# A change to a kernel

A Trainium2 kernel in raw Bass. Each change is traced through the code before it is run; then its result is given, and at the end why.

## The inputs

From the reference program:

~~~python
D_MODEL = 1024
BATCH = 1
SEQ = 512
DEPTH = 1
DEC_BATCH = 8
DEC_SEQ = 1
PAST_LEN = 2048
PAGE_SIZE = 128
MLA_HEADS = 8
D_NOPE = 128
D_ROPE = 64
D_QK = D_NOPE + D_ROPE
D_V = 128
D_LATENT = 512
ROPE_THETA = 10000.0
Q_BLOCK = 128
D_INNER = 2 * D_MODEL
SSM_HEADDIM = 64
SSM_HEADS = D_INNER // SSM_HEADDIM
SSM_GROUPS = 4
D_STATE = 128
CONV_W = 4
CONV_DIM = D_INNER + 2 * SSM_GROUPS * D_STATE
SSD_CHUNK = 128
PEER_HEADS = 8
N_KEYS = 128
N_EXPERTS = N_KEYS * N_KEYS
D_KEY = 256
PEER_TOPK = 16
TOK_BLOCK = 128
N_ADA = 6
EPS = 1e-6
IN_SPLITS = (MLA_HEADS * D_QK, D_LATENT, D_ROPE, D_INNER, CONV_DIM, SSM_HEADS, D_MODEL, D_MODEL)
IN_DIM = sum(IN_SPLITS)
IN_OFFSETS = tuple(int(v) for v in np.cumsum(IN_SPLITS)[:-1])
kernel_name = "hybrid_mla_ssd_peer_adaln_step"
~~~

## The kernel

This version passes the check below. Parts that the changes do not touch are left out, as marked.

~~~python
from contextlib import ExitStack, contextmanager
import numpy as np
import concourse.bass as bass
from concourse import mybir
F32 = mybir.dt.float32
I32 = mybir.dt.int32
F32R = mybir.dt.float32r
U32 = mybir.dt.uint32
ALU = mybir.AluOpType
ACT = mybir.ActivationFunctionType
X = mybir.AxisListType.X
P = 128
D = 1024
KD = D // P
TP = 512
TS = 8
T = TP + TS
TT = TP // P
H = 8
NOPE, ROPE, DV, LAT = 128, 64, 128, 512
DQK = NOPE + ROPE
KL = LAT // P
PAST, PAGE = 2048, 128
NT = PAST // PAGE
DI, HD, SH, G, N = 2048, 64, 32, 4, 128
KI = DI // P
CD = DI + 2 * G * N
KC = CD // P
CW = 4
PH, NK, DK, TK = 8, 128, 256, 16
SL = PH * TK
IN = H * DQK + LAT + ROPE + DI + CD + SH + 2 * D
EPS = 1e-6
HALF = T // 2
NEG = -1e30
C_Q, C_CKV, C_KPE, C_Z, C_XBC, C_DT, C_GA, C_GB = 0, 12, 16, 17, 33, 57, 58, 66
class Chain:
    def __init__(self, eng, sem):
        self.eng, self.sem, self.n = eng, sem, 0
# ... lines 40 to 43 left out
class Mem:
    def __init__(self, nc, ctx, tag):
        self.nc, self.ctx, self.tag = nc, ctx, tag
    def sb(self, name, shape, dt=F32):
        return self.ctx.enter_context(self.nc.sbuf_tensor(f"{self.tag}_{name}", shape, dt))
    def ps(self, name, shape, dt=F32):
        return self.ctx.enter_context(self.nc.psum_tensor(f"{self.tag}_{name}", shape, dt))
    def sem(self, name):
        return self.nc.alloc_semaphore(f"{self.tag}_{name}")
@contextmanager
def own_semaphores(nc):
    before = nc.snapshot_sems()
# ... lines 56 to 74 left out
    pool.affine_select(out=K["last"][:, :], in_=K["last"][:, :], compare_op=ALU.not_equal, fill=1.0,
                       base=-TS, pattern=[[0, P]], channel_multiplier=1)
# ... lines 77 to 88 stand in the diff
        at, n, b = self.columns[j], len(self.w), j % 2
        if j >= n:
            sp.wait_ge(self.multiplied, j + 1 - n)
        sp.dma_start(self.w[j % n], self.A["w_ada"].rearrange("l (k p) n -> p (l k) n", p=P)[:, :, at:at + self.group]).then_inc(self.w_in[j % n], 16)
        if j >= 2:
            sp.wait_ge(self.added, j - 1)
        sp.dma_start(self.bias[:, b, :], self.A["b_ada"][:, at:at + self.group].to_broadcast([TS + 1, self.group])).then_inc(self.bias_in[b], 16)
    def multiply(self, pe, j, ps):
        n = len(self.w)
        pe.wait_ge(self.w_in[j % n], 16 * (j // n + 1))
        if j >= self.banks:
            pe.wait_ge(self.copied, j + 1 - self.banks)
        for k in range(KD):
            q = k % 4
            last = pe.matmul(ps[WIDE * q:WIDE * q + WIDE, :], self.cT[:, k, :], self.w[j % n][:, k, :], start=(k < 4), stop=(k >= 4), skip_group_check=True)
        last.then_inc(self.multiplied, 1)
    def copy(self, act, j, ps):
        act.wait_ge(self.multiplied, j + 1)
        if j >= 2:
            act.wait_ge(self.summed, j - 1)
        act.activation(self.quarters[:, j % 2, :], ps, ACT.Copy).then_inc(self.copied, 1)
    def total(self, pe, j, ps):
        pe.wait_ge(self.copied, j + 1)
        if j >= self.banks:
            pe.wait_ge(self.added, j + 1 - self.banks)
        pe.matmul(ps[0:TS + 1, :], self.K["sum4"][:, :], self.quarters[:, j % 2, :], start=True, stop=True).then_inc(self.summed, 1)
    def add(self, dve, j, ps, out):
        dve.wait_ge(self.summed, j + 1)
        dve.wait_ge(self.bias_in[j % 2], 16 * (j // 2 + 1))
        dve.tensor_tensor(out, ps[0:TS + 1, :], self.bias[:, j % 2, :], ALU.add).then_inc(self.added, 1)
def conditioned(nc, A, K, S, h_hi, h_lo, ahead, W, ps, psP, spare, held):
    with ExitStack() as ctx:
        m = Mem(nc, ctx, "ada")
        ROWS = TS + 2
# ... lines 123 to 126 left out
        squares, gain = (m.sb("squares", [P, D]), W.w[:, 1].rearrange("p k n -> p (k n)")), m.sb("gain", [P, KD])
        ss, ms, rms, rstd = (m.sb(n, [P, TT + 1]) for n in ("ss", "ms", "rms", "rstd"))
        mul, add, root_table = m.sb("mul", [P, KD, TS + 1]), m.sb("add", [P, KD, TS + 1]), m.sb("root_table", [P, 1])
        psT, psM = m.ps("psT", [P, 2 * KD, ROWS]), m.ps("psM", [P, KD, TS + 1])
        turned_row = lambda j, i: (psM if j % 2 == 0 else psT[:, KD:2 * KD, 0:TS + 1])[:, 4 * (j // 2) + i, :]
        psA, psB, psX = ps[:, 0], ps[:, 1], psP[:, :, :].rearrange("p c (k n) -> p c k n", k=4)
        c_in, x_in, ahead_in = m.sem("c_in"), m.sem("x_in"), m.sem("ahead_in")
# ... lines 134 to 144 left out
        ada = AdaWeights(nc, m, A, K, [D, 0, D + ADA_GROUP, ADA_GROUP], 2, ADA_GROUP, [spare])
# ... lines 146 to 173 left out
        def _(pe):
            def multiply(j):
                ada.multiply(pe, j, psA[:, j % 2, :])
# ... lines 177 to 337 left out
def lower(dve, hi, lo, x, hi_made, lo_made, value):
    dve.wait_ge(hi_made, value)
    dve.tensor_tensor(lo, x, hi.bitcast(F32), ALU.subtract).then_inc(lo_made, 1)
def products(pe, out, w_parts, x_parts, first, last):
    (w_hi, w_lo), (x_hi, x_lo) = w_parts, x_parts
    pe.matmul(out, w_hi, x_hi, start=first, stop=False)
# ... lines 344 to 352 stand in the diff
        for c in range(first, min(end, len(self.chunks))):
            if c >= 2:
                sp.wait_ge(self.lowered, c - 1)
            of = self.chunks[c]
            if isinstance(of, tuple):
                for j in range(2):
                    sp.dma_start(self.w[:, c % 2, :, j * ROPE:(j + 1) * ROPE], of[j]).then_inc(self.halves_in, 16)
            else:
                sp.dma_start(self.w[:, c % 2], of).then_inc(self.w_in[c % 2], 16)
    def round(self, pool, c):
        if c < len(self.chunks):
            if isinstance(self.chunks[c], tuple):
                pool.wait_ge(self.halves_in, 32)
            else:
                pool.wait_ge(self.w_in[c % 2], 16 * sum(not isinstance(of, tuple) for of in self.chunks[c % 2:c + 1:2]))
            if c >= 4:
                pool.wait_ge(self.multiplied, c - 3)
            pool.tensor_copy(self.hi[:, c % 4], self.w[:, c % 2]).then_inc(self.rounded, 1)
    def lower(self, dve, c):
        if c < len(self.chunks):
            lower(dve, self.hi[:, c % 4], self.lo[:, c % 4], self.w[:, c % 2], self.rounded, self.lowered, c + 1)
    def product(self, pe, out, c, h_hi, h_lo):
        pe.wait_ge(self.lowered, c + 1)
        for k in range(KD):
            for s in range(2):
                cols = slice(s * HALF, (s + 1) * HALF)
                last = products(pe, out[:, s, 0:HALF], (self.hi[:, c % 4, k, :], self.lo[:, c % 4, k, :]),
                                (h_hi[:, k, cols], h_lo[:, k, cols]), k == 0, k == KD - 1)
        last.then_inc(self.multiplied, 1)
# ... lines 382 to 384 left out
class Steps:
    def __init__(self, eng, sem, n, turn):
        self.eng, self.sem, self.size, self.base, self.n = eng, sem, n, turn * n, 0
# ... lines 388 to 392 left out
        assert self.n == self.size, self.n
QO = (3, 0, 1, 2)
# ... lines 395 to 400 stand in the diff
        spaced = lambda at: self.v_space[:, at:at + KL * T].rearrange("p (k t) -> p k t", k=KL)
        self.raw, self.sq = spaced(0), spaced(KL * T)
        self.kpeT, self.kpe_sw = n.sb("kpeT", [ROPE, T]), n.sb("kpe_sw", [ROPE, T])
        self.cos, self.sin = n.sb("cos", [P, T]), n.sb("sin", [P, T])
        self.g_ckv = n.sb("g_ckv", [P, KL])
        self.gq_n, self.gk_n, self.gq_r, self.gk_r = (n.sb(k, [P, 1]) for k in ("gq_n", "gk_n", "gq_r", "gk_r"))
        self.sums, self.sums_in = shared[:, :].rearrange("p (h t) -> p h t", h=SH), [n.sem(f"sums_in{q}") for q in range(4)]
        self.w_uk, self.w_uv_space = shared[:, :].rearrange("p (k n) -> p k n", k=KL), n.sb("w_uv", [P, KL * H * DV])
        self.w_uv = self.w_uv_space[:, :].rearrange("p (k n) -> p k n", k=KL)
        self.q_n, self.q_r = n.sb("q_n", [P, H, T]), n.sb("q_r", [P, H // 2, TP])
        self.tok_space = n.sb("tok", [P, 3 * H * NOPE])
        self.q_sw = self.tok_space[:, 0:H // 2 * TP].rearrange("p (i t) -> p i t", i=H // 2)
        self.y_rstd = n.sb("y_rstd", [P, 2, HALF])
        self.qs_r, self.qs_sw = n.sb("qs_r", [ROPE, H, TS]), n.sb("qs_sw", [ROPE, H, TS])
        self.k_n_space, self.k_r_space = n.sb("k_n", [P, H * TP]), n.sb("k_r", [P, H // 2 * TP])
        self.ckv_in, self.rope_in, self.gains_in, self.w_uk_in, self.q_in, self.qs_in, self.q_r_in, self.w_uv_in, self.g_ssm_in, self.raw_sq = (
            n.sem(k) for k in ("ckv_in", "rope_in", "gains_in", "w_uk_in", "q_in", "qs_in", "q_r_in", "w_uv_in", "g_ssm_in", "raw_sq"))
    def load_latents(self, sp, A, proj):
        sp.dma_start(self.raw, proj[C_CKV:C_CKV + KL].rearrange("c p t -> p c t")).then_inc(self.ckv_in, 16)
# ... lines 420 to 423 left out
    def load_rope(self, sp, A, proj):
        half = ROPE // 2
        sp.dma_start(self.kpeT[:, :], proj[C_KPE, 0:ROPE, :]).then_inc(self.rope_in, 16)
        sp.dma_start(self.kpe_sw[0:half, :], proj[C_KPE, half:ROPE, :]).then_inc(self.rope_in, 16)
        sp.dma_start(self.kpe_sw[half:ROPE, :], proj[C_KPE, 0:half, :]).then_inc(self.rope_in, 16)
# ... lines 429 to 431 left out
    def load_queries(self, sp, A, proj):
        half = ROPE // 2
# ... lines 434 to 436 left out
        for e in range(2):
            at = e * ROPE
            sp.dma_start(self.q_r[at:at + ROPE], pairs[e, NOPE:DQK, :, 0:TP]).then_inc(self.q_r_in, 16)
            sp.dma_start(self.q_sw[at:at + half], pairs[e, NOPE + half:DQK, :, 0:TP]).then_inc(self.q_r_in, 16)
            sp.dma_start(self.q_sw[at + half:at + ROPE], pairs[e, NOPE:NOPE + half, :, 0:TP]).then_inc(self.q_r_in, 16)
        sp.dma_start(self.w_uv, A["w_uv"].rearrange("l (k p) h d -> p (l k) (h d)", p=P)).then_inc(self.w_uv_in, 16)
    def load_samples(self, sp, A, proj):
        half = ROPE // 2
        heads = proj.rearrange("c p t -> (c p) t")[0:H * DQK].rearrange("(h r) t -> r h t", h=H)
        sp.dma_start(self.qs_r[:], heads[NOPE:DQK, :, TP:T]).then_inc(self.qs_in, 16)
        sp.dma_start(self.qs_sw[0:half], heads[NOPE + half:DQK, :, TP:T]).then_inc(self.qs_in, 16)
        sp.dma_start(self.qs_sw[half:ROPE], heads[NOPE:NOPE + half, :, TP:T]).then_inc(self.qs_in, 16)
        column = lambda ap: ap.rearrange("(p a) -> p a", a=1)
        for n, r, g in ((self.gq_n, self.gq_r, A["g_q"]), (self.gk_n, self.gk_r, A["g_k"])):
# ... lines 451 to 460 stand in the diff
        kpe_tok, kpe_sq, kss = m.sb("kpe_tok", [P, NTL, ROPE]), m.sb("kpe_sq", [P, ROPE]), m.sb("kss", [P, NTL])
        by_token = m.sb("by_token", [P, 2, LAT])
# ... lines 463 to 469 stand in the diff
        v = I.v_space[:, 0:TT * H * DV].rearrange("p (t n) -> p t n", t=TT)
        q_sum, q_wide = v[:, 2, 0:TP], v[:, 3, :].rearrange("p (j n) -> p j n", j=2)
# ... lines 472 to 486 left out
        (keyed, key_squared, k_rooted, k_meaned, k_scaled, valued, v_copied, c_turned, c_copied, k_turned, k_copied, new_scored, newed) = (m.sem(n) for n in (
            "keyed", "key_squared", "k_rooted", "k_meaned", "k_scaled", "valued", "v_copied", "c_turned", "c_copied", "k_turned", "k_copied",
            "new_scored", "newed"))
        scored, shifted, exped, shared, p_turned, p_copied, weighed, kept = (m.sem(n) for n in (
# ... lines 491 to 495 left out
        halves = lambda ap: ap.rearrange("p (s t) -> p s t", s=2)
        @block.sync
        def _(sp):
            I.load_queries(sp, A, proj)
            sp.wait_ge(kpe_copied, 2)
            sp.dma_start(outs["kpe_p"][0, 0].rearrange("(t p) d -> p t d", p=P), kpe_tok[:, 0:TT, :]).then_inc(kpe_stored, 16)
            sp.dma_start(outs["kpe_s"][0, :, 0, :], kpe_tok[0:TS, TT, :]).then_inc(kpe_stored, 16)
            for t in range(TT):
                sp.wait_ge(c_copied, t + 1)
                sp.dma_start(outs["ckv_p"][0, 0, t * P:(t + 1) * P, :], by_token[:, t % 2, :]).then_inc(stored[t % 2], 16)
            sp.wait_ge(c_copied, NTL)
            sp.dma_start(outs["ckv_s"][0, :, 0, :], L["ckv_new"][:, :]).then_inc(kpe_stored, 16)
# ... lines 508 to 513 stand in the diff
            I.load_samples(pool, A, proj)
            pool.memset(select[:, :, :], 0.0).then_inc(zeroed, 1)
# ... lines 516 to 528 left out
        def _(pe):
# ... lines 530 to 535 left out
            def keys(t):
# ... lines 537 to 688 left out
        def _(act):
# ... lines 690 to 692 left out
            def squares(t):
# ... lines 694 to 782 left out
        def _(dve):
            then = Chain(dve, chain)
            wide = lambda ap, k: ap.unsqueeze(2).to_broadcast([ap.shape[0], ap.shape[1], k])
# ... lines 786 to 816 left out
                    then(dve.tensor_tensor(bank[q][:, w - P:w], bank[q][:, w - P:w], K["bias"][:, :], ALU.add))
# ... lines 818 to 896 left out
LAST = CW - 1 + TS
# ... lines 898 to 905 left out
def convolution(nc, A, K, S, W, FIRST, h_hi, h_lo, proj, outs, psP, ps):
    with ExitStack() as ctx:
# ... lines 908 to 911 left out
        rows_out = m.sb("rows_out", [LAST, 2, 512])
# ... lines 913 to 957 left out
        def _(act):
# ... lines 959 to 961 left out
            for c in range(KC + 1):
                if c < KC:
# ... lines 964 to 971 left out
                    act.activation(y[:, s, 0:TP], raw[:, s, 0:TP], ACT.Identity, scale=params[:, c, NR:NR + 1],
                                   bias=params[:, c, b0:b0 + 1])
# ... lines 974 to 1019 left out
def prompt_scan(nc, A, K, S, W, FIRST, h_hi, h_lo, proj, acs_dram, outs, shared, I, ps):
# ... lines 1021 to 1023 left out
    with ExitStack() as ctx:
# ... lines 1025 to 1053 left out
        gated, squared, paired, paired_last = m.sem("gated"), m.sem("squared"), m.sem("paired"), m.sem("paired_last")
# ... lines 1055 to 1059 left out
        TOKENS, CB, Y, GROWTH, USES = 0, 5, 6, 10, 14
# ... lines 1061 to 1163 left out
        def _(act):
# ... lines 1165 to 1171 left out
            def squares(first, end):
# ... lines 1173 to 1209 left out
        def _(dve):
# ... lines 1211 to 1221 left out
            for c in range(TT):
# ... lines 1223 to 1272 left out
                for g in range(G):
                    dve.wait_ge(grown, 4 * c + g + 1)
                    part, new = state[:, g * 512:(g + 1) * 512], bank_of(c, GROWTH + g)[:, :]
# ... lines 1276 to 1287 left out
def sample_scan(nc, A, K, S, W, FIRST, h_hi, h_lo, proj, acs_dram, outs, I, ps):
    ORDER = 9
    with ExitStack() as ctx:
# ... lines 1291 to 1297 left out
        bias, a_log = m.sb("bias", [SH, 1]), m.sb("a_log", [SH, 1])
# ... lines 1299 to 1303 left out
        NR_ = 2 * TS + 1
        rates_in, rates, dtx = m.sb("rates_in", [SH, NR_]), m.sb("rates", [P, KI, NR_]), m.sb("dtx", [P, KI, TS])
        y = m.sb("y", [P, KI, TS])
        psS, psB = m.ps("psS", [P, KI, NR_]), m.ps("psB", [P, 2, 512])
        wide = m.sb("wide", [P, 2 * G, P])
# ... lines 1309 to 1402 left out
        def _(dve):
# ... lines 1404 to 1441 left out
            for b in range(TS):
                at = {seq: c for c, seq in sequence_at.items()}[b]
                dve.tensor_copy(wide[:, :, :], S["x"][:, XB:XB + 2 * G, TP + b:TP + b + 1].to_broadcast([P, 2 * G, P])).then_inc(widened, 1)
# ... lines 1445 to 1463 left out
            lower_to(len(CHUNKS) + 2)
            then(dve.tensor_tensor(dtx[:, :, :], S["x"][:, 0:KI, TP:], S["skip"][:, :].rearrange("p (k a) -> p k a", a=1).to_broadcast([P, KI, TS]), ALU.mult))
# ... lines 1466 to 1501 stand in the diff
                W.round(pool, c)
        @block.tensor
        def _(pe):
            def branch(c, outs, first, ks):
                pe.wait_ge(W.lowered, c + 1)
                for k in range(KD):
                    if c < 3:
                        pe.wait_ge(lowered, KD * c + k + 1)
                    for out, cols in outs:
# ... lines 1511 to 1530 stand in the diff
                at = 2 * D + GROUP * j
                act.wait_ge(ada.added, j + 1)
                act.dma_start(ada_dram[:, at:at + GROUP], rows_out[:, j % 2, :]).then_inc(rows_stored[j % 2], 16)
            def copy_row(j):
                ada.copy(act, j, psC[:, 0:GROUP])
                if j >= 2:
                    store_row(j - 2)
# ... lines 1538 to 1554 stand in the diff
        def _(dve):
            def add_row(j):
                if j >= 2:
                    dve.wait_ge(rows_stored[j % 2], 16 * (j // 2))
                ada.add(dve, j, psD[0:TS + 1, 0:GROUP], rows_out[:, j % 2, :])
            def split_x(first, end):
                for n, k in enumerate(ORDER[first:end]):
                    at = slice(0, width(k))
                    lower(dve, x_hi[:, k, at], x_lo[:, k, at], x[:, k, at], rounded, lowered, first + n + 1)
            for c in range(3):
# ... lines 1565 to 1590 stand in the diff
PAGE_LAG = 5
PACED = 12
# ... lines 1593 to 1598 left out
QW = H
WX = QW + H * NOPE + QW
# ... lines 1601 to 1609 left out
def search_part(dve, find, found, exped, chosen, i, p, s, ids):
    s2, v, at, cand, cand2, best, j, part, hot, picked, count = (find[k] for k in (
        "s2", "v", "at", "cand", "cand2", "best", "j", "part", "hot", "picked", "count"))
    flat = lambda tile: tile[:, :, :].rearrange("p a b -> p (a b)")
    wide = [P, 2, TK, TK]
# ... lines 1615 to 1643 left out
    elif p == 9:
        dve.tensor_scalar(part[:, 0, :], j[:, :], 4, None, ALU.logical_shift_right)
        dve.tensor_scalar(part[:, 1, :], j[:, :], TK - 1, None, ALU.bitwise_and).then_inc(found, 1)
    elif p == 10:
        dve.tensor_tensor(hot[:, :, :, :], part[:, :, :].unsqueeze(3).to_broadcast(wide),
                          count[:, :].unsqueeze(1).unsqueeze(1).to_broadcast(wide), ALU.is_equal).then_inc(found, 1)
    elif p == 11:
        dve.tensor_tensor(hot[:, :, :, :], hot[:, :, :, :], at[:, :, :].unsqueeze(2).to_broadcast(wide), ALU.mult).then_inc(found, 1)
    elif p == 12:
        dve.tensor_reduce(picked[:, :, :], hot[:, :, :, :], X, ALU.add).then_inc(found, 1)
    else:
        dve.scalar_tensor_tensor(ids, picked[:, 0, :], float(NK), picked[:, 1, :], ALU.mult, ALU.add).then_inc(chosen, 1)
def experts(nc, A, K, L, parts, shared, D_, outs):
    with ExitStack() as ctx:
        m = Mem(nc, ctx, "mix")
        h2, gate2 = m.sb("h2", [P, 2, D]), m.sb("gate2", [P, D])
        ids, gate = m.sb("ids", [P, TT, SL], I32), m.sb("gate", [P, TT, SL])
        dots, coef = m.sb("dots", [P, 2, SL]), m.sb("coef", [P, 2, SL])
# ... lines 1662 to 1678 left out
        coef_s, coefs = m.sb("coef_s", [P, EXTRA]), m.sb("coefs", [P, EXTRA, TS])
        flat2 = lambda ap: ap.rearrange("p a b n -> p (a b n)")
# ... lines 1681 to 1693 stand in the diff
            ckv, kpe = e.sb("ckv", [P, NPG - SHARED, LAT]), e.sb("kpe", [P, NPG, ROPE])
            ckv_shared = shared[:, :].rearrange("p (r c) -> p r c", r=SHARED)
            ckvT, kpeT = e.sb("ckvT", [P, 2, KL, P]), e.sb("kpeT", [2 * ROPE, 2, P])
            wx = e.sb("wx", [P, KL, WX])
        e = Mem(nc, ctx, "smp")
        w_a, w_out_lo = e.sb("w_a", [P, H, D]), e.sb("w_out", [P, KD // 2, D])
        w_out_hi = shared[:, :].rearrange("p (k d) -> p k d", k=KD // 2)
        STEP = P + TS
        q_wide = e.sb("q_wide", [P, 2, PH, STEP])
        quarters = (o_raw, e.sb("quarter", [P, 512]))
        w_uv = flat2(sc[:, 0:16]).rearrange("p (k n) -> p k n", k=KL)
# ... lines 1705 to 1716 left out
        keys_s = shared[:, 0:2048].rearrange("p (s h n) -> p s h n", s=2, h=PH)
        keysT_s = shared[:, 2048:4096].rearrange("p (j n) -> p j n", j=2 * PH)
        pair = [m.ps(f"pair{b}", [P, 2, 512]) for b in range(4)]
        bank = [pair[b // 2][:, b % 2, :] for b in range(8)]
# ... lines 1721 to 1727 stand in the diff
        squared2, rooted2, chain = S("squared2"), S("rooted2"), S("chain")
        normed, h2_turned, h2_copied, h2_stored = S("normed"), S("h2_turned"), S("h2_copied"), S("h2_stored")
# ... lines 1730 to 1743 left out
        (uv_in, a_in, out_in, gate1_in, scale_in, shift_in, muls_made, x1s_in, wqs_in, keyss_in, gate2s_in) = (S(n) for n in (
            "uv_in", "a_in", "out_in", "gate1_in", "scale_in", "shift_in", "muls_made", "x1s_in", "wqs_in", "keyss_in", "gate2s_in"))
# ... lines 1746 to 1753 left out
        wide = lambda name: A[name].rearrange("l (k p) n -> p (l k) n", p=P)
        heads = lambda name: A[name].rearrange("l (k p) h d -> p (l k) (h d)", p=P)
        key_rows = [A[name].rearrange("l h n d -> n (l h) d") for name in ("peer_keys1", "peer_keys2")]
        ada_row = lambda i: D_["ada"][TS:TS + 1, i * D:(i + 1) * D].to_broadcast([P, D])
        ada_s = lambda i: D_["ada"][0:TS, i * D:(i + 1) * D]
        score_of = lambda unit: sc[:, unit]
        page_rows = lambda r: ckv[:, r, :] if r < NPG - SHARED else ckv_shared[:, r - (NPG - SHARED), :]
        ring = lambda g: (g + NPG - SHARED) % NPG
        rope_rows = lambda g: o_raw[:, g * ROPE:(g + 1) * ROPE] if g < SHARED else kpe[:, ring(g), :]
        rope_pair = lambda g: o_raw[:, g * ROPE:(g + 2) * ROPE] if g < SHARED else kpe[:, ring(g):ring(g) + 2, :].rearrange("p r c -> p (r c)")
        latent = lambda b: raw[:, b % 2, :, 2:4, :] if b % 2 == 0 else raw[:, b % 2, :, 0:4:3, :]
# ... lines 1765 to 1771 stand in the diff
        scores_before = [sum(len(g) for g in score_groups[:n]) for n in range(len(steps) + 1)]
        scores_ready = {(t, h): scores_before[n] + i + 1 for n, (h, _) in enumerate(steps) for i, ts in enumerate(score_groups[n]) for t in ts}
        score_rows = sc[:, :, :, :].rearrange("p (t h) s n -> p t h s n", t=TT)
        page_slot = [FIRST_PAGE + g * PAGE_SPAN // PAGES for g in range(PAGES)]
        page_at = {x: g for g, x in enumerate(page_slot)}
# ... lines 1777 to 1801 left out
        RESIDUAL_AT, NORM_AT = {2: 6, 3: 11}, {1: 1, 2: 8, 3: 13}
        SAMPLE_SEARCH = max(TAIL + 37, STEPS * (UNITS - 2) + STEPS // 2 + 1)
# ... lines 1804 to 1815 stand in the diff
            def query_weights(n):
                h = steps[n][0]
                if n >= 2:
                    sp.wait_ge(q_summed, 2 * (n - 1))
                    sp.wait_ge(keys_turned, n - 1)
# ... lines 1821 to 1827 stand in the diff
                sp.dma_start(D_["x1"][t], xt[t % 2]).then_inc(x1_stored[t % 2], 16)
                sp.wait_ge(normed, t + 1)
                if t < 2:
                    sp.wait_ge(x1_stored[t % 2], 16)
                    sp.dma_start(xt[t % 2], x_rows[t + 2]).then_inc(x_in[t + 2], 16)
                else:
                    sp.dma_start(D_["h2"][t], xt[t % 2]).then_inc(h2_stored, 16)
            query_weights(0)
            sp.dma_start(xt[1], x_rows[1]).then_inc(x_in[1], 16)
            query_weights(1)
            sp.dma_start(table[:, :], A["page_table"].rearrange("b n -> (b n)").unsqueeze(0)).then_inc(table_in, 16)
            sp.dma_start(gate2[:, :], ada_row(5)).then_inc(const_in, 16)
# ... lines 1840 to 1853 left out
            for e in range(2):
                sp.dma_start(q_pair[e * ROPE:(e + 1) * ROPE, :, e, :], L["q_rope"][0:ROPE]).then_inc(rope_spread, 16)
# ... lines 1856 to 1896 left out
        def _(pool):
# ... lines 1898 to 1906 left out
            for x in range(NSLOT + EXTRA + BEHIND):
# ... lines 1908 to 1919 left out
                for y in rows_at(x):
# ... lines 1921 to 1925 left out
                    pool.indirect_dma_start(v[:, y % VR, :], None, v_rows, bass.IndirectOffsetOnAxis(at, 0)).then_inc(v_in[y % VR], 16)
        @block.tensor
        def _(pe):
            def residual(t, c):
# ... lines 1930 to 1938 stand in the diff
                if t:
                    pe.wait_ge(normed, t + 1)
# ... lines 1941 to 1999 left out
            def page_bank(g, j):
                b, odd = g // NT, g // NT % 2
                lo, hi = ((QW * odd, 392), (392, 776), (776, WX - QW * (1 - odd)))[j]
# ... lines 2003 to 2145 left out
        def _(act):
# ... lines 2147 to 2172 left out
            def scores_copy(n):
# ... lines 2174 to 2177 left out
                for ts in score_groups[n]:
                    lo, c = ts[0], ts[0] // 2
# ... lines 2180 to 2202 left out
            def page_squares(g, j):
# ... lines 2204 to 2212 left out
                if j == 2 * odd:
                    lo = (2 * QW if g % 2 else 0) if not odd else 256
# ... lines 2215 to 2217 left out
            for x in range(XEND):
                if x % GS == GS - 1 and x < NSLOT:
                    half, at = x // SL % 2, x % SL - (GS - 1)
# ... lines 2221 to 2324 left out
        def _(dve):
# ... lines 2326 to 2398 left out
            for x in range(XEND):
# ... lines 2400 to 2440 left out
                    dve.tensor_tensor(mT_s[:, :, 0:TS], bank[3][:, 0:KD * TS].rearrange("p (k b) -> p k b", k=KD), parts["gate_a"][:, :, :], ALU.mult).then_inc(chain, 1)
# ... lines 2442 to 2492 left out
                if x >= GS + 2 and (x - GS - 2) % GS == 0:
                    g = (x - GS - 2) // GS
                    half, at = g * GS // SL % 2, g * GS % SL
# ... lines 2496 to 2502 left out
                        dve.scalar_tensor_tensor(coef[:, half, at:at + GS], coef[:, half, at:at + GS], find["total"][:, unit:unit + 1],
                                                 gate[:, g * GS // SL, at:at + GS], ALU.mult, ALU.mult).then_inc(weighted, 1)
# ... lines 2505 to 2508 left out
                    then(dve.scalar_tensor_tensor(coef_s[:, k:k + GS], coef_s[:, k:k + GS], find["total"][:, UNITS:UNITS + 1], gate_half[:, k:k + GS],
                                                  ALU.mult, ALU.mult))
# ... lines 2511 to 2525 left out
def step(nc, A, outs, D_):
    with ExitStack() as whole:
        m = Mem(nc, whole, "all")
        K = {name: m.sb(name, shape) for name, shape in (
            ("ident", [P, P]), ("ones", [P, P]), ("eps", [P, 1]))}
        L = {"q_lat": m.sb("q_lat", [P, KL, TS, H]), "q_rope": m.sb("q_rope", [2 * ROPE, TS, H]), "new": m.sb("new", [TS, TS, H]),
             "ckv_new": m.sb("ckv_new", [TS, LAT]), "o_lat": m.sb("o_lat", [P, TS, KL * H])}
        shared = m.sb("shared", [P, KD * TP])
        parts = {"gate_a": m.sb("gate_a", [P, KD, TS]), "b": m.sb("part_b", [P, KD, TS])}
        with ExitStack() as front:
            front.enter_context(own_semaphores(nc))
            m = Mem(nc, front, "frt")
            K.update({name: m.sb(name, shape) for name, shape in (
                ("bias", [P, P]), ("keep", [P, P]), ("last", [TS + 1, P]), ("cT", [P, KD, WIDE]), ("sum4", [P, TS + 1]))})
            with ExitStack() as later:
                x_lo = Mem(nc, later, "mrg").sb("x_lo", [P, KC, T], F32R)
            S = {"x": m.sb("x", [P, KC, T]), "skip": m.sb("skip", [P, KI]), "g_ssm": m.sb("g_ssm", [P, KI]),
                 "acs": m.sb("acs", [SH, T]), "dt": m.sb("dt", [SH, T]), "a": m.sb("a", [SH, 1]), "decay_s": m.sb("decay_s", [SH, TS]),
# ... lines 2544 to 2549 stand in the diff
                h_hi, h_lo = n.sb("h_hi", [P, KD, T], F32R), n.sb("h_lo", [P, KD, T], F32R)
                columns, (at_conv, at_step, at_scan) = projection_columns()
                view = A["w_in"].rearrange("l (k p) n -> p (l k) n", p=P)
                W = ProjectionWeights(nc, n, [tuple(view[:, :, a:a + ROPE] for a in at) if isinstance(at, tuple) else view[:, :, at:at + P] for at in columns])
                held, n_state = S["x"][:, KC - 6:KC, :].rearrange("p k t -> p (k t)")[:, 0:CD], TS * (CW - 1)
# ... lines 2555 to 2557 left out
                spare = shared[:, :].rearrange("p (k n) -> p k n", k=KD)
# ... lines 2559 to 2561 left out
                with ExitStack() as steps:
# ... lines 2563 to 2567 left out
                    sample_scan(nc, A, K, S, W, at_step, h_hi, h_lo, D_["proj"], D_["acs"], outs, I, ps)
                y_sq = prompt_scan(nc, A, K, S, W, at_scan, h_hi, h_lo, D_["proj"], D_["acs"], outs, shared, I, ps)
            oT = S["x"][:, KI:KC, :].rearrange("p k t -> p (k t)")
# ... lines 2571 to 2578 stand in the diff
def copies(nc, tag, pairs, name):
    with ExitStack() as ctx:
        done = Mem(nc, ctx, tag).sem(name)
        block = ctx.enter_context(nc.Block())
        @block.sync
# ... lines 2584 to 2589 left out
def load(nc, tag, pairs):
    copies(nc, tag, [(to[:], of) for to, of in pairs], "loaded")
# ... lines 2592 to 2594 left out
_OUTS = [('y_p', (1, TP, D)), ('y_s', (TS, 1, D)), ('ckv_p', (1, 1, TP, LAT)), ('kpe_p', (1, 1, TP, ROPE)),
         ('conv_p', (1, 1, CW - 1, CD)), ('ssm_p', (1, 1, SH, HD, N)), ('ckv_s', (1, TS, 1, LAT)), ('kpe_s', (1, TS, 1, ROPE)),
         ('conv_s', (1, TS, CW - 1, CD)), ('ssm_s', (1, TS, SH, HD, N))]
def rope_tables():
    half = ROPE // 2
# ... lines 2600 to 2603 left out
def kernel(**inputs):
# ... lines 2605 to 2609 left out
    arrays, A = {}, {}
    def give(name, a):
        arrays[f"in_{name}"] = a
        A[name] = nc.dram_tensor(f"in_{name}", a.shape, _mybir.dt.from_np(a.dtype), kind="ExternalInput").ap()
# ... lines 2614 to 2618 left out
    outs = {name: nc.dram_tensor(f"out_{name}", shape, F32, kind="ExternalOutput").ap() for name, shape in _OUTS}
    D_ = {name: nc.dram_tensor(f"keep_{name}", shape, dt, kind="Internal").ap() for name, shape, dt in (
# ... lines 2621 to 2625 left out
~~~

## The check

Each version is built for the chip and then run in the instruction-level simulator with its race detector on. The run must end, and the outputs must be finite and agree with the reference within bounds. A version can fail by a data race, a semaphore race, a deadlock, NaN or inf, wrong values, a read of memory that it has not written, or a refusal by the build. The simulator fills memory that was never written with NaN and refuses most reads of bytes that still belong to an earlier tile.

## Change 1, to the kernel above

~~~diff
--- before.py
+++ after.py
@@ -77,12 +77,11 @@
 WIDE = 32
 ADA_GROUP = 512
 class AdaWeights:
-    def __init__(self, nc, m, A, K, columns, banks, group, more=()):
+    def __init__(self, nc, m, A, K, columns, banks, group, more=(), places=None):
         self.A, self.K, self.columns, self.banks, self.group = A, K, columns, banks, group
         self.cT = K["cT"]
-        w = m.sb("w_ada", [P, 2, KD, group])
+        w, self.quarters, self.bias = places or (m.sb("w_ada", [P, 2, KD, group]), m.sb("quarters", [P, 2, group]), m.sb("bias", [TS + 1, 2, group]))
         self.w = [w[:, 0], w[:, 1], *more]
-        self.quarters, self.bias = m.sb("quarters", [P, 2, group]), m.sb("bias", [TS + 1, 2, group])
         self.w_in, self.bias_in = [m.sem(f"ada_in{b}") for b in range(len(self.w))], [m.sem(f"bias_in{b}") for b in range(2)]
         self.multiplied, self.copied, self.summed, self.added = (m.sem("ada_" + n) for n in ("multiplied", "copied", "summed", "added"))
     def load(self, sp, j):
@@ -344,9 +343,9 @@
     pe.matmul(out, w_hi, x_lo, start=False, stop=False)
     return pe.matmul(out, w_lo, x_hi, start=False, stop=last)
 class ProjectionWeights:
-    def __init__(self, nc, n, chunks):
+    def __init__(self, nc, n, chunks, places=None):
         self.chunks = chunks
-        self.w, self.hi, self.lo = n.sb("w", [P, 2, KD, P]), n.sb("w_hi", [P, 4, KD, P], F32R), n.sb("w_lo", [P, 4, KD, P], F32R)
+        self.w, self.hi, self.lo = places or (n.sb("w", [P, 2, KD, P]), n.sb("w_hi", [P, 4, KD, P], F32R), n.sb("w_lo", [P, 4, KD, P], F32R))
         self.w_in, self.halves_in = [n.sem(f"w_in{b}") for b in range(2)], n.sem("halves_in")
         self.rounded, self.lowered, self.multiplied = (n.sem(k) for k in ("rounded", "lowered", "multiplied"))
     def load(self, sp, first, end):
@@ -395,6 +394,7 @@
 AT = {3: 0, 0: 1, 1: 2, 2: 3}
 PACK = (0, P, 3 * P, 6 * P)
 INPUTS_PLACE, AFTER_QUERIES = 26448, 704
+EARLY, OUT_WEIGHTS_SPACE = 2, 912
 class AttentionInputs:
     def __init__(self, n, shared):
         self.v_space = n.sb("v", [P, 2 * KL * T])
@@ -451,10 +451,11 @@
             sp.dma_start(n[:, :], column(g[0, 0:NOPE])).then_inc(self.gains_in, 16)
             for at in (0, ROPE):
                 sp.dma_start(r[at:at + ROPE, :], column(g[0, NOPE:DQK])).then_inc(self.gains_in, 16)
-def attention(nc, A, K, L, I, proj, oT, spare, outs, yT, g_ssm, y_sq):
+def attention(nc, A, K, L, I, proj, oT, spare, outs, yT, g_ssm, y_sq, merge_weights):
     with ExitStack() as ctx:
         m = Mem(nc, ctx, "att")
         NTL = TT + 1
+        root_q, rqs, nrqs = (m.sb(k, [P, TT * H]) for k in ("root_q", "rqs", "nrqs"))
         ckvT = m.sb("ckvT", [P, KL, T])
         rstd = m.sb("rstd", [P, 2, HALF])
         turned_k, turned_s = m.sb("turned_k", [ROPE, T]), m.sb("turned_s", [ROPE, H, TS])
@@ -463,7 +464,6 @@
         select = m.sb("select", [P, 3, WIDE])
         gg_n, gg_r = m.sb("gg_n", [P, 1]), m.sb("gg_r", [P, 1])
         qs_sq, rs, qs = m.sb("qs_sq", [ROPE, H, TS]), m.sb("rs", [P, H, TS]), m.sb("qs", [P, H, WIDE])
-        root_q, rqs, nrqs = (m.sb(k, [P, TT * H]) for k in ("root_q", "rqs", "nrqs"))
         key_sq, ss, root_k, rk = m.sb("key_sq", [P, H, NOPE]), *(m.sb(k, [P, H]) for k in ("ss", "root_k", "rk"))
         mask = m.sb("mask", [TS, TS, H])
         top, shift, total, share = (m.sb(n, [P, TT]) for n in ("top", "shift", "total", "share"))
@@ -508,6 +508,8 @@
             sp.wait_ge(kpe_stored, 48)
             sp.wait_ge(stored[0], 32)
             sp.wait_ge(stored[1], 32)
+            sp.wait_ge(newed, 1)
+            merge_weights.load(sp, 0, EARLY)
         @block.gpsimd
         def _(pool):
             I.load_rope(pool, A, proj)
@@ -1466,36 +1468,60 @@
             dve.tensor_tensor(S["x"][:, 0:KI, TP:], dtx[:, :, :], y[:, :, :], ALU.add)
 WQ = 2 * P
 BIG = -3.0e38
-def merge(nc, A, K, proj, x, x_lo, mT, parts, ada_dram):
+class MergePlaces:
+    GROUP = ADA_GROUP // 2
+    ROWS = 4 * D // GROUP
+    def __init__(self, nc, m, A, K):
+        self.x_hi = m.sb("x_hi", [P, KC, T], F32R)
+        wide = lambda name: A[name].rearrange("l (k p) n -> p (l k) n", p=P)
+        hi, lo = m.sb("w_hi", [P, 4, KD, P], F32R), m.sb("w_lo", [P, 4, KD, P], F32R)
+        self.gate, self.part = m.sb("gate", [P, 2, 2, T]), m.sb("part", [P, 2, TP])
+        self.rows_out = m.sb("rows_out", [TS + 1, 2, self.GROUP])
+        quarters, bias = m.sb("quarters", [P, 2, self.GROUP]), m.sb("bias", [TS + 1, 2, self.GROUP])
+        m.sb("space", [P, OUT_WEIGHTS_SPACE])
+        self.out_weights = m.sb("w_ada", [P, KD, 512])
+        w_ada = self.out_weights[:, :, :].rearrange("p (b k) n -> p b (k n)", b=2).rearrange("p b (k n) -> p b k n", k=KD)
+        w = m.sb("w", [P, 2, KD, P])
+        self.W = ProjectionWeights(nc, m, [wide(name)[:, k:k + KD, d * P:(d + 1) * P] for d in range(KD) for name, k in (("w_br_a", 0), ("w_br_b", 0), ("w_br_b", KD))], (w, hi, lo))
+        self.ada = AdaWeights(nc, m, A, K, [2 * D + self.GROUP * j for j in range(self.ROWS)], 1, self.GROUP, (), (w_ada, quarters, bias))
+def merge(nc, A, K, M, proj, x, x_lo, mT, parts, ada_dram):
     with ExitStack() as ctx:
         m = Mem(nc, ctx, "mrg")
-        GROUP = ADA_GROUP // 2
-        ROWS = 4 * D // GROUP
-        x_hi = m.sb("x_hi", [P, KC, T], F32R)
-        wide = lambda name: A[name].rearrange("l (k p) n -> p (l k) n", p=P)
-        W = ProjectionWeights(nc, m, [wide(name)[:, k:k + KD, d * P:(d + 1) * P] for d in range(KD) for name, k in (("w_br_a", 0), ("w_br_b", 0), ("w_br_b", KD))])
-        gate, part = m.sb("gate", [P, 2, 2, T]), m.sb("part", [P, 2, TP])
-        rows_out = m.sb("rows_out", [TS + 1, 2, GROUP])
+        ROWS, x_hi, W, ada, gate, part, rows_out = M.ROWS, M.x_hi, M.W, M.ada, M.gate, M.part, M.rows_out
+        GROUP = M.GROUP
         psA, psB = m.ps("psA", [P, 2, 512]), m.ps("psB", [P, 2, 2, 512])
         psC, psD = m.ps("psC", [P, 512]), m.ps("psD", [P, 512])
         gate_in = [m.sem(f"gate_in{b}") for b in range(2)]
         rounded, lowered, opened, gated, parted, used = (m.sem(n) for n in ("x_rounded", "x_lowered", "opened", "gated", "parted", "used"))
         rows_stored = [m.sem(f"rows_stored{b}") for b in range(2)]
-        ada = AdaWeights(nc, m, A, K, [2 * D + GROUP * j for j in range(ROWS)], 1, GROUP)
+        position = [1 + 20 * j // ROWS for j in range(ROWS)]
+        row_at = {p: j for j, p in enumerate(position)}
+        LAST_ROW = position[-1] + 1
+        out_in = m.sem("out_in")
         ORDER = list(range(KI, KC)) + list(range(KI))
         width = lambda k: TP if k >= KI else T
         block = ctx.enter_context(nc.Block())
         @block.sync
         def _(sp):
-            for d in range(KD):
-                b = d % 2
-                W.load(sp, 3 * d, 3 * d + 3)
-                if d >= 2:
-                    sp.wait_ge(used, d - 1)
-                for j, c in enumerate((C_GA, C_GB)):
-                    sp.dma_start(gate[:, b, j, :], proj[c + d]).then_inc(gate_in[b], 16)
-                ada.load(sp, 2 * d)
-                ada.load(sp, 2 * d + 1)
+            for p in range(3 * KD):
+                if p >= EARLY:
+                    W.load(sp, p, p + 1)
+                if p % 3 == 2:
+                    d, b = p // 3, p // 3 % 2
+                    if d >= 2:
+                        sp.wait_ge(used, d - 1)
+                    for j, c in enumerate((C_GA, C_GB)):
+                        sp.dma_start(gate[:, b, j, :], proj[c + d]).then_inc(gate_in[b], 16)
+                for j in range(ROWS):
+                    if p == (2 if j < 2 else position[j - 2] + 4):
+                        ada.load(sp, j)
+            for j in range(ROWS):
+                if position[j - 2] + 4 >= 3 * KD:
+                    ada.load(sp, j)
+            for half in range(2):
+                sp.wait_ge(ada.multiplied, ROWS - 1 + half)
+                sp.dma_start(M.out_weights[:, 4 * half:4 * half + 4, :], A["w_out"].rearrange("l (k p) n -> p (l k) n", p=P)[:, 4 * half:4 * half + 4, 0:512]).then_inc(out_in, 16)
+            sp.wait_ge(out_in, 32)
         @block.gpsimd
         def _(pool):
             for c in range(3 * KD):
@@ -1511,20 +1537,21 @@
                         last = products(pe, out, (W.hi[:, c % 4, k, :], W.lo[:, c % 4, k, :]), (x_hi[:, ks + k, cols], x_lo[:, ks + k, cols]),
                                         first and k == 0, not first and k == KD - 1 or ks == KI and k == KD - 1)
                 last.then_inc(W.multiplied, 1)
-            for d in range(KD):
-                b = d % 2
+            for p in range(3 * KD):
+                d, i, b = p // 3, p % 3, p // 3 % 2
                 halves = [(psB[:, b, s, 0:HALF], slice(s * HALF, (s + 1) * HALF)) for s in range(2)]
-                if d >= 2:
-                    pe.wait_ge(used, d - 1)
-                branch(3 * d, [(psA[:, b, :], slice(0, TP))], True, KI)
-                if d:
-                    ada.total(pe, 2 * d - 1, psD[:, 0:GROUP])
-                ada.multiply(pe, 2 * d, psC[:, 0:GROUP])
-                branch(3 * d + 1, halves, True, 0)
-                ada.total(pe, 2 * d, psD[:, 0:GROUP])
-                ada.multiply(pe, 2 * d + 1, psC[:, 0:GROUP])
-                branch(3 * d + 2, halves, False, KD)
-            ada.total(pe, ROWS - 1, psD[:, 0:GROUP])
+                if i == 0:
+                    if d >= 2:
+                        pe.wait_ge(used, d - 1)
+                    branch(p, [(psA[:, b, :], slice(0, TP))], True, KI)
+                else:
+                    branch(p, halves, i == 1, (i - 1) * KD)
+                if p in row_at:
+                    if row_at[p]:
+                        ada.total(pe, row_at[p] - 1, psD[:, 0:GROUP])
+                    ada.multiply(pe, row_at[p], psC[:, 0:GROUP])
+                if p == LAST_ROW:
+                    ada.total(pe, ROWS - 1, psD[:, 0:GROUP])
         @block.scalar
         def _(act):
             def store_row(j):
@@ -1538,17 +1565,17 @@
             def round_x(first, end):
                 for k in ORDER[first:end]:
                     act.activation(x_hi[:, k, 0:width(k)], x[:, k, 0:width(k)], ACT.Copy).then_inc(rounded, 1)
-            round_x(0, 2 * KD)
-            for d in range(KD):
-                b = d % 2
-                copy_row(2 * d)
-                if d == 0:
-                    round_x(2 * KD, KC)
-                act.wait_ge(gate_in[b], 32 * (d // 2 + 1))
-                act.activation(gate[:, b], gate[:, b], ACT.Sigmoid).then_inc(opened, 1)
-                copy_row(2 * d + 1)
-            store_row(ROWS - 2)
-            store_row(ROWS - 1)
+            round_x(0, KC)
+            for p in range(3 * KD):
+                if p in row_at:
+                    copy_row(row_at[p])
+                if p % 3 == 1:
+                    d, b = p // 3, p // 3 % 2
+                    act.wait_ge(gate_in[b], 32 * (d // 2 + 1))
+                    act.activation(gate[:, b], gate[:, b], ACT.Sigmoid).then_inc(opened, 1)
+                if p == LAST_ROW:
+                    store_row(ROWS - 2)
+                    store_row(ROWS - 1)
             for b in range(2):
                 act.wait_ge(rows_stored[b], 16 * (ROWS // 2))
         @block.vector
@@ -1565,26 +1592,25 @@
                 split_x(KD * c, KD * c + 2)
                 W.lower(dve, c)
                 split_x(KD * c + 2, KD * c + KD)
-            for d in range(KD):
-                b = d % 2
-                gate_b = gate[:, b, 1, :]
-                halves = lambda ap: ap.rearrange("p (s t) -> p s t", s=2)
-                if d:
-                    add_row(2 * d - 1)
-                W.lower(dve, 3 * d + 3)
-                W.lower(dve, 3 * d + 4)
-                add_row(2 * d)
-                W.lower(dve, 3 * d + 5)
-                dve.wait_ge(opened, d + 1)
-                dve.wait_ge(W.multiplied, 3 * d + 3)
-                dve.tensor_tensor(halves(gate_b), psB[:, b, :, 0:HALF], halves(gate_b), ALU.mult).then_inc(gated, 1)
-                dve.tensor_tensor(part[:, b, :], psA[:, b, :], gate[:, b, 0, 0:TP], ALU.mult).then_inc(parted, 1)
-                dve.tensor_copy(parts["gate_a"][:, d, :], gate[:, b, 0, TP:])
-                dve.wait_ge(gated, d + 1)
-                dve.tensor_copy(parts["b"][:, d, :], gate_b[:, TP:])
-                dve.wait_ge(parted, d + 1)
-                dve.tensor_tensor(mT[:, d, :], part[:, b, :], gate_b[:, 0:TP], ALU.add).then_inc(used, 1)
-            add_row(ROWS - 1)
+            for p in range(3 * KD):
+                if row_at.get(p):
+                    add_row(row_at[p] - 1)
+                if p == LAST_ROW:
+                    add_row(ROWS - 1)
+                W.lower(dve, p + 3)
+                if p % 3 == 2:
+                    d, b = p // 3, p // 3 % 2
+                    gate_b = gate[:, b, 1, :]
+                    halves = lambda ap: ap.rearrange("p (s t) -> p s t", s=2)
+                    dve.wait_ge(opened, d + 1)
+                    dve.wait_ge(W.multiplied, 3 * d + 3)
+                    dve.tensor_tensor(halves(gate_b), psB[:, b, :, 0:HALF], halves(gate_b), ALU.mult).then_inc(gated, 1)
+                    dve.tensor_tensor(part[:, b, :], psA[:, b, :], gate[:, b, 0, 0:TP], ALU.mult).then_inc(parted, 1)
+                    dve.tensor_copy(parts["gate_a"][:, d, :], gate[:, b, 0, TP:])
+                    dve.wait_ge(gated, d + 1)
+                    dve.tensor_copy(parts["b"][:, d, :], gate_b[:, TP:])
+                    dve.wait_ge(parted, d + 1)
+                    dve.tensor_tensor(mT[:, d, :], part[:, b, :], gate_b[:, 0:TP], ALU.add).then_inc(used, 1)
 GS = 4
 UR, VR, NPG = 6, 7, 24
 LAG, BEHIND = 7, 6
@@ -1681,13 +1707,14 @@
         v, u = m.sb("v", [P, VR, D]), m.sb("u", [P, UR, D])
         xt, mul2, add2 = [flat2(sc[:, 8 + 4 * b:12 + 4 * b]) for b in range(2)], flat2(sc[:, 16:20]), flat2(sc[:, 20:24])
         gate1, gain2 = flat2(sc[:, 24:28]), flat2(sc[:, 28:32])
-        squares, w_hi = gain2, v[:, VR - 4:VR, :]
+        squares, w_second = gain2, v[:, VR - 4:VR, :].rearrange("p r d -> p (r d)").rearrange("p (k n) -> p k n", k=KD)
         mT = shared[:, :].rearrange("p (k t) -> p k t", k=KD)
         with ExitStack() as early:
             e = Mem(nc, early, "chs")
             h2T, wq = e.sb("h2T", [P, KD, TP]), e.sb("wq", [P, 2, KD, WQ])
-            keys, keysT, qT = e.sb("keys", [P, 2, 2, P]), e.sb("keysT", [P, 2, 2, P]), e.sb("qT", [P, 2, TP])
-            w_lo = e.sb("w_lo", [P, KD // 2, D])
+            keys, keysT = e.sb("keys", [P, 2, 2, P]), e.sb("keysT", [P, 2, 2, P])
+            w_first = e.sb("w_first", [P, KD, 512])
+            qT = e.sb("qT", [P, 2, TP])
         with ExitStack() as middle:
             e = Mem(nc, middle, "pag")
             SHARED = 8
@@ -1721,7 +1748,7 @@
         psT, psK, psN, psO = bank[0], bank[1], (bank[2], bank[3], bank[4]), bank[5]
         acc = pair[3][:, :, :].rearrange("p c n -> p (c n)")
         S = m.sem
-        x_in, x1_stored, wo_in = [S(f"x_in{t}") for t in range(TT)], [S(f"x1_stored{b}") for b in range(2)], [S(f"wo_in{j}") for j in range(4)]
+        x_in, x1_stored, wo_in = [S(f"x_in{t}") for t in range(TT)], [S(f"x1_stored{b}") for b in range(2)], [S(f"wo_in{j}") for j in range(2)]
         half_normed = S("half_normed")
         gate1p_in, res_summed, x1_made, mul_made = S("gate1p_in"), S("res_summed"), S("x1_made"), S("mul_made")
         gain_in, add_in, const_in, table_in, wx_in = S("gain_in"), S("add_in"), S("const_in"), S("table_in"), S("wx_in")
@@ -1765,7 +1792,7 @@
         turned_part = lambda b: raw[:, b % 2, :, 0:2, :] if b % 2 == 0 else raw[:, b % 2, :, 1:3, :]
         by_pair = lambda ap: ap.rearrange("p (n e) h -> p n e h", e=2)
         w_out_k = lambda k: (w_out_lo if k < KD // 2 else w_out_hi)[:, k % (KD // 2), :]
-        wo_k = lambda k: (w_lo if k < KD // 2 else w_hi)[:, k % (KD // 2), :]
+        wo_k = lambda k, c: (w_second if c else w_first)[:, k, :]
         FIRST = 3
         steps = [(h, (0,)) for h in range(FIRST)] + [(h, tuple(range(TT))) for h in range(FIRST, PH)] + [(h, tuple(range(1, TT))) for h in range(FIRST)]
         score_groups = [[[t for t in tiles if t // 2 == c] for c in range(2) if any(t // 2 == c for t in tiles)] for _, tiles in steps]
@@ -1804,12 +1831,10 @@
         @block.sync
         def _(sp):
             x_rows = A["x_prompt"].rearrange("b (t p) d -> t p (b d)", p=P)
-            for c in range(2):
-                if c:
-                    sp.dma_start(xt[0], x_rows[0]).then_inc(x_in[0], 16)
-                    sp.dma_start(gate1, ada_row(2)).then_inc(gate1p_in, 16)
-                for j, part in enumerate((w_lo, w_hi)):
-                    sp.dma_start(part[:, :, c * 512:(c + 1) * 512], wide("w_out")[:, 4 * j:4 * j + 4, c * 512:(c + 1) * 512]).then_inc(wo_in[2 * c + j], 16)
+            for j in range(2):
+                sp.dma_start(w_second[:, 4 * j:4 * j + 4, :], wide("w_out")[:, 4 * j:4 * j + 4, 512:1024]).then_inc(wo_in[j], 16)
+            sp.dma_start(xt[0], x_rows[0]).then_inc(x_in[0], 16)
+            sp.dma_start(gate1, ada_row(2)).then_inc(gate1p_in, 16)
             sp.dma_start(gain2, A["g_ffn"].to_broadcast([P, D])).then_inc(gain_in, 16)
             sp.dma_start(mul2, ada_row(4)).then_inc(gain_in, 16)
             sp.dma_start(add2, ada_row(3)).then_inc(add_in, 16)
@@ -1821,7 +1846,7 @@
                 for side in range(2):
                     sp.dma_start(keys[:, n % 2, side, :], key_rows[side][:, h, :]).then_inc(keys_in[n % 2], 16)
                 if n == 0:
-                    sp.wait_ge(wo_in[3], 16)
+                    sp.wait_ge(wo_in[1], 16)
                 sp.dma_start(wq[:, n % 2], wide("peer_wq")[:, :, h * WQ:(h + 1) * WQ]).then_inc(wq_in[n % 2], 16)
             def rows_out(t):
                 sp.wait_ge(x1_made, t + 1)
@@ -1930,9 +1955,9 @@
                 if t >= 2 and c == 0:
                     pe.wait_ge(x1_made, t - 1)
                 for k in range(KD):
-                    if t == 0 and k % 4 == 0:
-                        pe.wait_ge(wo_in[2 * c + k // 4], 16)
-                    last = pe.matmul(pair[3 - 3 * (t % 2)][:, c, :], mT[:, k, t * P:(t + 1) * P], wo_k(k)[:, c * 512:(c + 1) * 512], start=(k == 0), stop=(k == KD - 1))
+                    if t == 0 and c and k % 4 == 0:
+                        pe.wait_ge(wo_in[k // 4], 16)
+                    last = pe.matmul(pair[3 - 3 * (t % 2)][:, c, :], mT[:, k, t * P:(t + 1) * P], wo_k(k, c), start=(k == 0), stop=(k == KD - 1))
                 last.then_inc(res_summed, 1)
             def turn_rows(t):
                 src = h2[:, t, :] if t < 2 else xt[t % 2]
@@ -2544,6 +2569,8 @@
                  "dt_tok": m.sb("dt_tok", [P, TT, SH]), "acs_tok": m.sb("acs_tok", [P, TT, SH])}
             with ExitStack() as later:
                 I = AttentionInputs(Mem(nc, later, "mla"), shared)
+            with ExitStack() as later:
+                M = MergePlaces(nc, Mem(nc, later, "mrg"), A, K)
             with ExitStack() as part:
                 part.enter_context(own_semaphores(nc))
                 n = Mem(nc, part, "inp")
@@ -2571,8 +2598,8 @@
             with ExitStack() as part:
                 part.enter_context(own_semaphores(nc))
                 Mem(nc, part, "mla").sb("place", [P, INPUTS_PLACE])
-                attention(nc, A, K, L, I, D_["proj"], oT, S["x"][:, KI:KC, :], outs, S["x"][:, 0:KI, :], S["g_ssm"], y_sq)
-            merge(nc, A, K, D_["proj"], S["x"], x_lo, shared[:, :].rearrange("p (k t) -> p k t", k=KD), parts, D_["ada"])
+                attention(nc, A, K, L, I, D_["proj"], oT, S["x"][:, KI:KC, :], outs, S["x"][:, 0:KI, :], S["g_ssm"], y_sq, M.W)
+            merge(nc, A, K, M, D_["proj"], S["x"], x_lo, shared[:, :].rearrange("p (k t) -> p k t", k=KD), parts, D_["ada"])
         with ExitStack() as part:
             part.enter_context(own_semaphores(nc))
             experts(nc, A, K, L, parts, shared, D_, outs)
~~~

### Trace

1. Hunks in order.
   - `AdaWeights` and `ProjectionWeights` take `places`.
   - New constants `EARLY, OUT_WEIGHTS_SPACE = 2, 912`.
   - `attention` moves `root_q, rqs, nrqs` before `ckvT`, and its SP queue loads merge chunks 0 and 1.
   - `MergePlaces` holds the SBUF tensors of merge, with `space`, `w_ada` and `w` last.
   - The loops of `merge` go by chunk `p`. Rows are placed by `position`, and half of `w_out` is loaded into `M.out_weights`.
   - `experts` gets `w_first` and `w_second`, moves `qT`, and cuts `wo_in` to two semaphores. `residual` reads through `wo_k(k, c)`.
   - `step` creates `M` and passes it on.

2. Shapes. `out_weights` is [P,8,512]. Its view is "p (b k) n -> p b (k n)", two rows of 2048 floats, then k=8 and n=256. This matches GROUP = 256. Buffer 0 is k rows 0–3 and buffer 1 is rows 4–7. Both `places` tuples are non-empty, so `places or` takes them. Writers of `w`, `quarters` and `bias` keep their names.

3. Space, in floats. Outer: K 257, L 256+64+64+512+256 = 1152, shared 4096, parts 128, so 5633. Front K adds 649. S adds 12480+16+16+520+520+1+8+128+128 = 13817. The base is 20099. M: 12480+4096+4096+2080+1024+512+512+512+912 = 26224, then `w_ada` 4096 and `w` 2048, so 32368. The end is 52467 floats, 209868 bytes. The Trainium skill's SBUF page gives about 208 KiB, so about 3,000 bytes remain for any small alignment padding.

4. Does the early load hit live attention bytes? `w` is at 30320..32368 from the base. Attention: place to 26448, the moved three (96) to 26544, `ckvT` to 28624, `rstd` to 29144, turned to 29728, `kpe_tok`, `kpe_sq`, `kss` to 30117, `by_token` to 31141, `select` to 31237, gains to 31239, `qs_sq`, `rs`, `qs` to 31623, `key_sq` to 32647. `by_token` is closed by `c_copied` at NTL and by `stored[0]` and `stored[1]` at 32. `mask` and the softmax tiles lie above 32368. `rqs` and its companions, needed by prompt scores, now lie below. `select`, `qs` and `key_sq` depend on `newed`; the instruction that increments it is left out. Its name and the preceding `new_scored` fit the end of the sample part, but the printed lines do not prove that every `key_sq` read has ended.

5. Semaphores of the early load. M is created before the inner `own_semaphores`, so its semaphores belong to the front scope. `load(sp, 0, 2)` increments `w_in[0]` and `w_in[1]` once each. Merge starts at `p >= EARLY`; chunk 2 waits `lowered >= 1`. `round(0)` waits 16, `round(2)` waits 32. No double load and no missing chunk.

6. Row positions. `1 + 20*j//16` gives 1,2,3,4,6,7,8,9,11,12,13,14,16,17,18,19: all distinct, with LAST_ROW 20. SP loads rows 0 and 1 at p=2, row 2 at 5, row 3 at 6, row 4 at 7, row 5 at 8, and row 15 at 17+4 = 21. In the trailing loop, j=0 looks at `position[-2]+4` = 22 and j=1 at 23, both below 24. Is any row loaded twice? No; that loop loads nothing.

7. First trips. PE p=1 multiplies row 0, whose weights come at SP p=2 after W.load(2), which needs `lowered >= 1` from the DVE prologue. PE p=2 runs branch(2), total(0) after ACT copy 0, then multiply(1). DVE p=2 adds row 0. PE p=3 needs row 2, loaded at SP p=5: W.load(5) needs `lowered >= 4`, which DVE p=0 makes. The gates of d=1 wait for nothing. The row's weight DMA is issued before its wait `added >= 1`. This proceeds.

8. Middle trip. PE p=11 multiplies row 8. SP loads row 8 at position[6]+4 = 12. W.load(12) waits `lowered >= 11`, while PE branch(11) already needs 12. Row 7 is loaded at SP 11, where the d=3 gates wait `used >= 2`, produced at DVE 5. Row 7's bias wait is `added >= 6`, row 5's add, made at DVE position[6] = 8. DVE p=8 puts `add_row` before `W.lower(11)`, so the SP wait and the lowering do not form a cycle.

9. Last trips. PE p=19 does total(14), multiply(15); p=20 does total(15), which waits `added >= 15` from DVE p=19. DVE p=20 adds row 15 after row 13's store, issued by ACT at p=19. ACT p=20 stores rows 14 and 15, and the final waits of 128 on both semaphores are met. The sigmoid of d=7 at ACT p=22 needs gates from SP p=23, where `used >= 6` comes from DVE p=17. No cycle. `W.lower(p+3)` past 23 does nothing.

10. Overwrite of the ada weights. Buffer 0 is last read by row 14, giving `multiplied` 15; buffer 1 by row 15, giving 16. The waits are `ROWS - 1 + half`, 15 and 16. `out_in` is waited only at the full 32. The Trainium skill's DMA page says only full increments show landed data, and this sum satisfies that for both DMAs. SP holds the block open until then.

11. Who writes `w_first`? Only `M.out_weights`, at float 20099+26224 = 46323 before alignment padding. The early layout puts 4096+4096+512+512 = 9216 before `w_first`, so it must start 9216 floats before `M.out_weights`. Visible allocations reach part of this; the rest are left out, so the 912 cannot be checked. Such placement by equal address also exists for `x_lo` and `I`, though there the same handle writes and reads. This depends on address equality.

12. Does moving `qT` expose it? From the early start, `qT` moves from 9216..10240 to 13312..14336. `wx` lies at 8192+1536+1024+256 = 11008..15168, so it now overlaps `qT`, where before, of the early tensors, it overlapped only `w_lo`. If the `wx` DMA waited only for the residual, it would race. Its wait is left out. `ckv` overlaps `h2T` from offset 0, so page loads must already come late; nothing printed shows `wx` earlier. `kpe` now overlaps `w_first` but overlapped old `qT`, which lived longer.

13. `w_second` has 4096 floats in the last four v rows. Its halves are waited at t=0, c=1, k=0 and 4. For c=0 the matmul needs no semaphore because merge drained `out_in`. The `wq` wait on `wo_in[1]` names an existing semaphore.

14. Forecast. The printed schedule closes, and the space fits. The open points are the meaning of `newed`, the address match of `w_first`, and the `wx` wait. The riskiest new access whose closure is printed is the refill of the ada buffers, closed by `sp.wait_ge(ada.multiplied, ROWS - 1 + half)`. A pass is more likely; a data race is the next candidate.

Verdict before the run: it passes the check (chance of passing: 66 in 100).

### Result

The version read memory that it had not written, or went out of bounds.

~~~text
RuntimeError: Attempt to read data for sbuf tensor chs_w_first (id: 197) accessed memory that's potentially conflicting with
  - mrg_w_ada (line 48, 
~~~

## Trying a fix

Step 11 pointed at this place but left only the address open. The message refuses a read through `chs_w_first`, id 197, of bytes it ties to `mrg_w_ada`; line 48 belongs to the latter, as the allocation line in `Mem.sb`, and the text is cut after it. The last SP loads of `merge` fill `M.out_weights`, then `residual` reads for c = 0 through `w_first`, a tensor that nothing writes. Change 1 added both names. A semaphore cannot cure that: the reader needs the writer's handle, while `experts` keeps its reservation so that no early tensor is placed there. This is how `I` and `x_lo` work. No other printed hand-over of change 1 swaps handles: `M.W` and `M.ada` read what they load.

~~~diff
--- before.py
+++ after.py
@@ -1680,5 +1680,5 @@
     else:
         dve.scalar_tensor_tensor(ids, picked[:, 0, :], float(NK), picked[:, 1, :], ALU.mult, ALU.add).then_inc(chosen, 1)
-def experts(nc, A, K, L, parts, shared, D_, outs):
+def experts(nc, A, K, L, parts, shared, D_, outs, w_first):
     with ExitStack() as ctx:
         m = Mem(nc, ctx, "mix")
@@ -1714,5 +1714,5 @@
             h2T, wq = e.sb("h2T", [P, KD, TP]), e.sb("wq", [P, 2, KD, WQ])
             keys, keysT = e.sb("keys", [P, 2, 2, P]), e.sb("keysT", [P, 2, 2, P])
-            w_first = e.sb("w_first", [P, KD, 512])
+            e.sb("w_first", [P, KD, 512])
             qT = e.sb("qT", [P, 2, TP])
         with ExitStack() as middle:
@@ -2603,5 +2603,5 @@
         with ExitStack() as part:
             part.enter_context(own_semaphores(nc))
-            experts(nc, A, K, L, parts, shared, D_, outs)
+            experts(nc, A, K, L, parts, shared, D_, outs, M.out_weights)
 def copies(nc, tag, pairs, name):
     with ExitStack() as ctx:
~~~

The matmuls for c = 0 now read the tensor that the two drained DMAs wrote, and no allocation changes size. The risk is the constant 912: if the reservation does not lie exactly on `mrg_w_ada`, `keys`, `keysT` or `qT` may overwrite part of the weights. Left-out allocations decide that. A race of `wx` with the moved `qT` may also have been hidden. The constant looks chosen for an exact match, so a pass is likelier. Chance of passing: 72 in 100.

The patched version failed with a data race.

~~~text
RaceCondition: Single-core race (core 0)
WRITE(chs_qT) without proper synchronization with prior op WRITE(pag_wx) that updates mix_wx_in to 16, but this WRITE only waited on mix_wx_in >= 0 since its last clear or decrement (24 increments before that are not counted). The prior op is SDMA packets on HWDGE queue of SP (qSPDynamicHW) engines 0,1,2,3,4,5,6,7,8,9,10,11,12,13,14,15 (#237 on engine 0).
Prior Instruction I-10250 :  SP DMACopy wait:S[mix_res_summed]>=8 out=[dt.float32@pag_wx_set+8:[[4160, 128], [1040, 4], [1, 1024]]] in=[dt.float32@in_w_uk_set:[[1024, 128], [131072, 4], [1, 1024]]] queue=qSPDynamicHW mode=Copy oob_is_err=True cce_op=AluOpType.bypass single_packet=False ant_dge_precooked=True  update:S[mix_wx_in]+=16
[cut]
~~~

### A second try, on top of the first

The first fault is gone; the run now shows a race that it hid, the one step 12 feared. The DMA that fills `pag_wx` waits only for `mix_res_summed` at 8, the end of the residual sums, and later `chs_qT` is written with no wait on `mix_wx_in`. From the common start, `wx` covers 11008 to 15168. Change 1 moved `qT` from 9216 to 13312, inside it; only the output weights may lie under `wx`. A wait for `wx` before `qT` would not save it from being overwritten. This repair parts them while `w_first` stays at 9216. `qT` takes the 1024 floats of `keys` and `keysT`, which move above; `ckvT` then covers `qT`, `wx` covers `w_first` and a gap, and `kpe` covers `keys` and `keysT` again.

~~~diff
--- before.py
+++ after.py
@@ -1713,14 +1713,16 @@
             e = Mem(nc, early, "chs")
             h2T, wq = e.sb("h2T", [P, KD, TP]), e.sb("wq", [P, 2, KD, WQ])
+            qT = e.sb("qT", [P, 2, TP])
+            e.sb("w_first", [P, KD, 512])
+            e.sb("gap", [P, 320])
             keys, keysT = e.sb("keys", [P, 2, 2, P]), e.sb("keysT", [P, 2, 2, P])
-            e.sb("w_first", [P, KD, 512])
-            qT = e.sb("qT", [P, 2, TP])
         with ExitStack() as middle:
             e = Mem(nc, middle, "pag")
             SHARED = 8
-            ckv, kpe = e.sb("ckv", [P, NPG - SHARED, LAT]), e.sb("kpe", [P, NPG, ROPE])
+            ckv = e.sb("ckv", [P, NPG - SHARED, LAT])
             ckv_shared = shared[:, :].rearrange("p (r c) -> p r c", r=SHARED)
             ckvT, kpeT = e.sb("ckvT", [P, 2, KL, P]), e.sb("kpeT", [2 * ROPE, 2, P])
             wx = e.sb("wx", [P, KL, WX])
+            kpe = e.sb("kpe", [P, NPG, ROPE])
         e = Mem(nc, ctx, "smp")
         w_a, w_out_lo = e.sb("w_a", [P, H, D]), e.sb("w_out", [P, KD // 2, D])
~~~

Now `ckvT` is at 8192, `kpeT` at 9216, `wx` from 9472 to 13632 and `kpe` up to 15168, so the middle total is unchanged. `keys` starts at 13632, clear of `wx`, and the early total is 14656. The new risk is the whole of `ckvT` on `qT`, which query step 10 still uses; before change 1 only the first `ckvT` buffer lay there, on the second half of `qT`. Left-out page slots decide that, though a pass is likelier. Chance of passing: 66 in 100.

The patched version passed the check.

On this input no refusal or race remains; the patched version was not run on a chip. The patch removes the refusal by a shared handle and the race by separation, keeping the prefetch and giving up a 320-float gap. Of `w_first`, `wx` covers all but the first 256 floats, from 9216 to 9472; those lie under `kpeT`. Letting `ckvT` cover `qT`, which step 10 still uses, rested on left-out lines. No run tested the layout hunks apart.

## Why change 1 failed

Ownership decides the first fault. The check states that most reads of bytes that still belong to an earlier tile are refused, so in the simulator an equal address mostly does not let one tensor read what was written through another. Before change 1, `experts` loaded both halves of `w_out` into `w_lo` and `w_hi` and read them through those names.

On a chip likely only the checker objects to that read: `sp.wait_ge(out_in, 32)` lands both halves first, and the repair leaves the start at 9216 floats into the early layout, now 4096+4096+1024. Full address equality rests on unprinted allocations, and no chip was run.

The second fault follows another rule: two tensors whose lives overlap need separate bytes, because a wait can order their writes but cannot keep both values. The weights `wx` are fetched once the residual sums end, while queries still go through `qT`. Before the change the residual weights `w_lo`, from 10240 to 14336, lay under `wx`, and its DMA waited for their last reads; `qT` ended at 10240, below 11008.

The trace in hindsight. Step 11 went wrong. It asked who writes `w_first`, answered "Only `M.out_weights`", and even noted that for `x_lo` and `I` "the same handle writes and reads". It then treated the case as one that "depends on address equality". `w_first = e.sb(...)` beside `sp.dma_start(M.out_weights[...])`, with no `M` among the arguments of `experts`, showed the failure whether or not the addresses matched. Step 13 was right that the c=0 matmul needs no semaphore of its own, and the passing patch adds none; but the drain of `out_in` orders the data and does not change its owner. Step 14 listed the address match as one of three open points and held a pass more likely.

Step 12 counted the overlap of `wx` and `qT` rightly and named its condition, a DMA that waits only for the residual. The second run showed that wait. Its reassurance that nothing printed shows `wx` earlier was no evidence of safety, and the data race that step 14 named as the next candidate was there behind the first fault. In the patched version `qT` ends at 9216 and `wx` begins at 9472. The recounted sums of steps 3 and 4 and the row positions of step 6 hold.

To carry over. When a change prefetches data in one scope for a later scope to read at the same SBUF address, check that the later read uses the handle that was written; under this checker a matching address and a drained semaphore are not enough. When a change moves a tensor, check for each new overlap that the first write of the later tensor waits for the last use of the earlier one, and count an unprinted wait as a risk.
